# A change to a kernel

A Trainium2 kernel in raw Bass. Each change is traced through the code before it is run; then its result is given, and at the end why.

## The inputs

From the reference program:

~~~python
D_MODEL = 1024
BATCH = 1
SEQ = 512
DEPTH = 2
N_EVEN = (DEPTH + 1) // 2
N_ODD = DEPTH // 2
D_PLE = 256
D_FF = 4 * D_MODEL
DN_ALPHA = (2.0 * DEPTH) ** 0.25
DN_BETA = (8.0 * DEPTH) ** -0.25
LN_EPS = 1e-5
NEG = -1e30
A_HEADS = 4
A_DH = D_MODEL // 8
A_W = A_HEADS * A_DH
A_CONV = 4
A_CHUNK = 64
B_HEADS = 8
B_DH = 64
B_W = B_HEADS * B_DH
B_KV = 2
B_HPG = B_HEADS // B_KV
B_KVW = B_KV * B_DH
B_CMP_LEN = 32
B_CMP_STRIDE = 16
B_CMP_HID = 128
B_SEL_BLK = 64
B_SEL_N = 16
B_WIN = 512
B_QBLK = 64
C_HEADS = 8
C_DN = 128
C_DR = 64
C_DV = 128
C_QL = 512
C_KVL = 256
C_IDX_HEADS = 8
C_IDX_DH = 64
C_IDX_DR = 32
C_TOPK = 256
C_QBLK = 128
ROPE_BASE = 10000.0
EVEN_SIZES = (A_W, A_W, A_W, A_W, A_HEADS, A_HEADS, B_W, B_KVW, B_KVW, B_KVW, B_KVW, B_KVW, B_KVW, 3 * B_HEADS)
ODD_SIZES = (C_QL, C_KVL, C_DR, C_IDX_DH, C_IDX_HEADS)
D_MIX = D_MODEL
CHUNK = 128
A_GROUPS = 4
A_WIDTH = D_MIX // 4
A_HEAD = A_WIDTH // A_GROUPS
B_GROUPS = 4
B_WIDTH = D_MIX // 4
CONV_W = 3
def setup_inputs(seed=0):
    out = dict(first_inputs(seed))
    for name, value in second_inputs(seed + 1).items():
        if name != "x":
            out[name + "_2"] = value
    return out
def setup_inputs(seed=0):
    import zlib
    import numpy as np
    out = dict(_drawn_inputs(seed))
    spreads = {}
    factors = {'e_a_i_b': 8.0,
     'e_a_norm': 8.0,
     'e_b_cmp_pos': 8.0,
     'e_b_cmp_w1': 5.015,
     'e_b_cmp_w2': 2.897,
     'e_b_g_b': 8.0,
     'o_q_norm': 8.0,
     'o_kv_norm': 8.0,
     'o_ik_g': 8.0,
     'o_ik_b': 8.0}
    for name, (base, spread) in spreads.items():
        noise = np.random.default_rng([zlib.crc32(name.encode()), seed]).standard_normal(out[name].shape)
        drawn = base * np.exp(spread * noise) if base else spread * noise
        out[name] = __import__('jax').numpy.asarray(drawn.astype(out[name].dtype))
    for name, factor in factors.items():
        out[name] = (out[name] * factor).astype(out[name].dtype)
    return out
~~~

## The kernel

This version passes the check below. Parts that the changes do not touch are left out, as marked.

~~~python
from contextlib import ExitStack
import numpy as np
import concourse.bass as bass
from concourse import mybir
F = mybir.dt.float32
R = mybir.dt.float32r
B = mybir.dt.bfloat16
I32 = mybir.dt.int32
ACT = mybir.ActivationFunctionType
ALU = mybir.AluOpType
AX = mybir.AxisListType.X
T, D, DFF, DFF2 = 512, 1024, 4096, 2816
NT = T // 128
ALPHA = 4.0 ** 0.25
NEG = -1e30
SLOT = 2048
NRAW, NSPL, LOOK = 2, 2, 1
ODD_W = 904
C_ID, C_CM, C_CMT, C_CMP, C_TRI, C_SEL, C_INV, C_ROW = 0, 128, 256, 384, 512, 640, 1152, 1200
C_N = 1201
K_DEC, K_COS, K_SIN = 0, 2048, 2304
K_N = 2560
P_CONV, P_QN, P_KVN, P_CV2, P_GN, P_BS, P_POS = 0, 32, 36, 38, 50, 58, 66
P_GB, P_IKG, P_IKB, P_VN, P_IB, P_FB = 130, 154, 218, 282, 794, 795
P_N = 796
def flat(x):
    if x is None:
        return []
    if isinstance(x, list):
        return [t for y in x for t in flat(y)]
    return [x]
class Lane:
    def __init__(self, nc, eng, name):
        self.eng, self.name, self.sem, self.n, self.seen = eng, name, nc.alloc_semaphore(name), 0, {}
        self.work = []
    def need(self, *toks):
        best = {}
        for name, sem, v in flat(list(toks)):
            if v > self.seen.get(name, 0) and v > best.get(name, (None, 0))[1]:
                best[name] = (sem, v)
        for name, (sem, v) in best.items():
            self.eng.wait_ge(sem, v)
            self.seen[name] = v
    def sig(self, ins):
        self.n += 1
        ins.then_inc(self.sem, 1)
        return (self.name, self.sem, self.n)
    def on(self, needs, f, *a, **k):
        self.need(needs)
        self.work = self.sig(f(*a, **k))
        return self.work
    def last(self):
        return [(self.name, self.sem, self.n)] if self.n else []
class Dma:
    def __init__(self, nc, name):
        self.name, self.sem, self.n = name, nc.alloc_semaphore(name), 0
    def start(self, lane, needs, out, in_):
        lane.need(needs)
        lane.eng.dma_start(out, in_).then_inc(self.sem, 16)
        self.n += 16
        return (self.name, self.sem, self.n)
    def tok(self):
        return (self.name, self.sem, self.n)
class Banks:
    def __init__(self, nc, pe):
        self.t = [nc.alloc_psum_tensor(f"bank{i}", [128, 512], F) for i in range(8)]
        self.free, self.held, self.i, self.pe = [[] for _ in range(8)], [False] * 8, 0, pe
    def get(self):
        for _ in range(8):
            b = self.i
            self.i = (b + 1) % 8
            if not self.held[b]:
                self.held[b] = True
                self.pe.need(self.free[b])
                return b
        raise RuntimeError("no PSUM bank is free")
    def put(self, b, *toks):
        assert self.held[b]
        self.free[b], self.held[b] = flat(list(toks)), False
class Weights:
    def __init__(self, nc, sp, ac, dv, po, plan):
        self.nc, self.sp, self.ac, self.dv, self.po, self.plan = nc, sp, ac, dv, po, plan
        self.raw = [nc.alloc_sbuf_tensor(f"wraw{i}", [128, SLOT], F) for i in range(NRAW)]
        self.hi = [nc.alloc_sbuf_tensor(f"whi{i}", [128, SLOT], R) for i in range(NSPL)]
        self.lo = [nc.alloc_sbuf_tensor(f"wlo{i}", [128, SLOT], R) for i in range(NSPL)]
        self.dma = [Dma(nc, f"s_w{i}") for i in range(NRAW)]
        self.rawfree, self.splfree = [[] for _ in range(NRAW)], [[] for _ in range(NSPL)]
        self.ready, self.i, self.ahead, self.loaded = {}, 0, 0, 0
        self.arrived, self.quick, self.used, self.whole = {}, 0, set(), ("cmp",)
    def load(self, end=None):
        while self.loaded < (end or len(self.plan)) and (self.loaded < NRAW or self.loaded - NRAW in self.used):
            j = self.loaded
            _, ap = self.plan[j]
            kt, c = ap.shape[1], ap.shape[2]
            r = j % NRAW
            dst = self.raw[r][:, 0:kt * c].rearrange("p (k c) -> p k c", c=c)
            self.arrived[j] = self.dma[r].start(self.sp, self.rawfree[r], dst, ap)
            self.loaded += 1
    def split(self):
# ... lines 100 to 109 left out
        t = self.ac.sig(self.nc.scalar.activation(hi, raw, ACT.Copy))
        m = n // 2 if self.quick or j == 0 else n
        u = []
        for lane, eng, c in ((self.po, self.nc.gpsimd, slice(0, m)), (self.dv, self.nc.vector, slice(m, n))):
            if c.start < c.stop:
                lane.need(needs, t)
                u.append(lane.sig(eng.tensor_tensor(lo[:, c], raw[:, c], hi[:, c].bitcast(F), ALU.subtract)))
        self.quick = max(0, self.quick - 1)
        self.ready[j] = [t, u]
        self.free(j, [t, u])
    def free(self, j, toks):
        self.rawfree[j % NRAW] = toks
        self.used.add(j)
        self.load()
    def prepare(self):
        while self.ahead <= min(self.i + LOOK, len(self.plan) - 1):
            self.split()
    def get(self, tag, later=0):
        j = self.i + later
        assert self.plan[j][0] == tag, (self.plan[j][0], tag)
        self.prepare()
        kt, c = self.plan[j][1].shape[1:]
        s = j % NSPL
        view = [x[s][:, 0:kt * c].rearrange("p (k c) -> p k c", c=c) for x in (self.hi, self.lo)]
        return view[0], view[1], self.ready[j]
    def get_raw(self, tag):
        j = self.i
        assert self.plan[j][0] == tag and tag in self.whole
        self.prepare()
        kt, c = self.plan[j][1].shape[1:]
        return self.raw[j % NRAW][:, 0:kt * c].rearrange("p (k c) -> p k c", c=c), self.arrived[j]
    def done(self, tok):
        j = self.i
        self.i += 1
        if self.plan[j][0] in self.whole:
            self.free(j, [tok])
        else:
            self.splfree[j % NSPL] = [tok]
def build(nc, I, out):
    PE, DV, AC = Lane(nc, nc.tensor, "s_pe"), Lane(nc, nc.vector, "s_dv"), Lane(nc, nc.scalar, "s_ac")
    PO, SP = Lane(nc, nc.gpsimd, "s_po"), Lane(nc, nc.sync, "s_sp")
    V, A, G, M = nc.vector, nc.scalar, nc.gpsimd, nc.tensor
    banks = Banks(nc, PE)
    bk = banks.t
    def barrier():
        every = [PE.last(), DV.work, AC.work, PO.work]
        for lane in (DV, AC, PO):
            lane.need(every)
    def kview(name, idx=None):
        ap = I[name] if idx is None else I[name][idx]
        return ap.rearrange("(k p) c -> p k c", p=128)
    plan = []
    def add_fm(tag, v, c0, c1, step=256):
        for c in range(c0, c1, step):
            plan.append((tag, v[:, :, c:min(c + step, c1)]))
    def k_parts(nk):
        return [(k, min(k + 4, nk)) for k in range(0, nk, 4)]
    def add_tm(tag, v, c0, c1):
        nk = v.shape[1]
        for c in range(c0, c1, 512):
            for k, kn in k_parts(nk):
                plan.append((tag, v[:, k:kn, c:min(c + 512, c1)]))
    def chunks(n):
        return [(a, min(a + 8, n)) for a in range(0, n, 8)]
# ... lines 174 to 183 left out
    def plan_mlp(i):
        v1, v2 = kview("mlp_w1", i), kview("mlp_w2", i)
        for a, b in chunks(DFF // 128):
            add_fm("up", v1, a * 128, b * 128)
            add_tm("down", v2[:, a:b, :], 0, D)
        add_tm("ple", kview("ple_w", i), 0, D)
        add_tm("gate", kview("ple_gate_w", i), 0, D)
    def plan_glu(g, u, d, l):
        vg, vu, vd = kview(g, l), kview(u, l), kview(d, l)
        for a, b in chunks(DFF2 // 128):
            for c in range(a, b, 2):
                add_fm("glu", vg, c * 128, c * 128 + 256)
                add_fm("glu", vu, c * 128, c * 128 + 256)
            add_tm("down", vd[:, a:b, :], 0, D)
# ... lines 198 to 215 left out
    def sb(name, shape, dt=F):
        return nc.alloc_sbuf_tensor(name, shape, dt)
# ... lines 218 to 229 left out
    W = Weights(nc, SP, AC, DV, PO, plan)
# ... lines 231 to 236 left out
    def load_inputs(stage):
        W.load(1)
        for n in range(4):
            s_xt[n].start(SP, [], stage[:, 2 * n:2 * n + 2, :], I["xT"][n * 256:(n + 1) * 256, :].rearrange("(k p) t -> p k t", p=128))
        W.load(2)
        s_c.start(SP, [], con[:, :], I["con"])
        s_c.start(SP, [], par[:, :], I["par"])
        s_x.start(SP, [], h[:, :, :], I["x"].rearrange("(t p) d -> p t d", p=128))
    def load_rest():
        for lane in (DV, AC, PE, PO):
            lane.need(s_c.tok())
        DV.on([], V.tensor_copy, idb[:, :], ident)
        DV.on([], V.memset, eps[:, 0:1], 1e-5)
        AC.need(DV.on([], V.memset, eps[:, 1:2], 1e-6))
        PE.need(DV.on([], V.tensor_copy, cmb[:, :, :], con[:, C_CM:C_CM + 384].rearrange("p (a b) -> p a b", b=128)))
    def split_out(bank, dst, i, cols=slice(0, T), scale=None, needs=None, width=T):
        src = bk[bank][:, 0:width]
        hi, lo = dst[0][:, i, cols], dst[1][:, i, cols]
        if scale is None:
            t = AC.on([PE.last(), needs], A.activation, hi, src, ACT.Copy)
            u = DV.on([t, needs], V.tensor_tensor, lo, src, hi.bitcast(F), ALU.subtract)
        else:
            t = AC.on([PE.last(), needs], A.activation, hi, src, ACT.Copy, scale=scale)
            u = DV.on([t, needs], V.scalar_tensor_tensor, lo, src, scale, hi.bitcast(F), ALU.mult, ALU.subtract)
        return [t, u]
    def mm3(o, lh, ll, rh, rl, start, stop):
        M.matmul(o, lh, rh, start=start, stop=False)
        M.matmul(o, lh, rl, start=False, stop=False)
        return M.matmul(o, ll, rh, start=False, stop=stop)
    def fm_slots(tag, slots, src, nk=8, need=None):
        def product(w, m, b, cols):
            wh, wl, ready = w
            PE.need(ready)
            for k in range(nk):
                if need:
                    PE.need(need[k])
                i = mm3(bk[b][:, cols], wh[:, k, m * 128:m * 128 + 128], wl[:, k, m * 128:m * 128 + 128],
                        src[0][:, k, cols], src[1][:, k, cols], k == 0, k == nk - 1)
            return PE.sig(i)
        if pending or moved:
            two, slots = slots[:2], slots[2:]
            got = [{} for _ in two]
            turn(0)
            turn(1)
            for p in range(2):
                for x, (f, n, use) in enumerate(two):
                    w = W.get(tag, x if p == 0 else 0)
                    turned(2 * p)
                    turned(2 * p + 1)
                    for m in range(n):
                        if p == 0:
                            got[x][m] = banks.get()
                        t = product(w, m, got[x][m], slice(256 * p, 256 * p + 256))
                        if p == 0 and m == 0:
                            turn(2 + x)
                    if p:
                        W.done(t)
                        W.prepare()
                        for m in range(n):
                            use(f + m, got[x][m])
        for f, n, use in slots:
            w = W.get(tag)
            for m in range(n):
                b = banks.get()
                t = product(w, m, b, slice(0, T))
                use(f + m, b)
            W.done(t)
    def fm(tag, c0, c1, step, src, use, nk=8, need=None):
        fm_slots(tag, [(c // 128, min(step, c1 - c) // 128, use) for c in range(c0, c1, step)], src, nk, need)
    def fm_units(tag, c0, c1, step, src, use, nk=8):
        for c in range(c0, c1, step):
            wh, wl, ready = W.get(tag)
            PE.need(ready)
            for m in range(0, min(step, c1 - c), 128):
                b = banks.get()
                for k in range(nk):
                    i = mm3(bk[b][:, :], wh[:, k, m:m + 128], wl[:, k, m:m + 128], src[0][:, k, :], src[1][:, k, :],
                            k == 0, k == nk - 1)
                t = PE.sig(i)
                if m + 128 >= min(step, c1 - c):
                    W.done(t)
                    W.prepare()
                use((c + m) // 128, b)
                yield
    def tm_units(tag, c0, c1, step, src, use, nk=8):
        for c in range(c0, c1, step):
            wh, wl, ready = W.get(tag)
            PE.need(ready)
            n = min(step, c1 - c)
            for tt in range(NT):
                turned(tt)
                s = slice(tt * 128, tt * 128 + 128)
                b = banks.get()
                for k in range(nk):
                    i = mm3(bk[b][:, 0:n], src[0][:, k, s], src[1][:, k, s], wh[:, k, 0:n], wl[:, k, 0:n],
                            k == 0, k == nk - 1)
# ... lines 333 to 338 left out
    def run(units):
        for _ in units:
            pass
    def tm(tag, c0, c1, src, use, nk=8, need=None, early=False, turns=True):
        def part(w, k, kn, tt, b, n):
            wh, wl, ready = w
            PE.need(ready)
            if turns:
                turned(tt)
            s = slice(tt * 128, tt * 128 + 128)
            for kk in range(k, kn):
                if need:
                    PE.need(need[kk])
                i = mm3(bk[b][:, 0:n], src[0][:, kk, s], src[1][:, kk, s],
                        wh[:, kk - k, :], wl[:, kk - k, :], kk == 0, kk == nk - 1)
            return PE.sig(i)
        for c in range(c0, c1, 512):
            n = min(512, c1 - c)
            if early and c + 512 >= c1:
                W.quick = 4
                k1 = k_parts(nk)[0][1]
# ... lines 360 to 403 left out
    def turn(tt):
        finish_norm(tt)
        if tt in pending and norm["kind"] != "final":
            src, needs = pending.pop(tt)
            moved[tt] = turn_tile(src, tt, needs)
            norm["z", tt % 2] = PE.last()
    def turned(tt):
        turn(tt)
        PE.need(moved.pop(tt, []))
    def next_norm(kind, *names):
        tok = []
        for n, row in enumerate(names):
            tok = s_gb.start(PO, norm.get("free"), gb[:, n, :], row.to_broadcast([128, D]))
        norm.update(kind=kind, gains=tok)
    def stats_part(tt, c):
        if norm["kind"] != "none":
            DV.on([DV.last()], V.bn_stats, st[:, tt, c // 512, :], h[:, tt, c:c + 512])
        if c == 0 and tt == NT - 1:
            AC.on([], A.activation, rs[:, 15:16], eps[:, 0:1], ACT.Sqrt)
    def norm_tile(tt):
# ... lines 424 to 429 left out
        if kind == "ln":
            t = AC.on([t], A.activation, r, var, ACT.Sqrt, bias=eps[:, 0:1])
        else:
            t = DV.on([t], V.scalar_tensor_tensor, var, mean, mean, var, ALU.mult, ALU.add)
            t = AC.on([t], A.activation, r, var, ACT.Sqrt, bias=eps[:, 1:2])
        u = None
# ... lines 436 to 442 left out
    def finish_norm(tt):
# ... lines 444 to 448 left out
        if kind == "ln":
            t = DV.on([t, u], V.scalar_tensor_tensor, x, x, r, gb[:, 1, :], ALU.mult, ALU.add)
            pending[tt] = (x, t)
        else:
            if kind != "final" and tt - 2 in pending:
                turned(tt - 2)
            z = x if kind == "final" else zt[0][:, tt % 2, :]
            t = DV.on([t, norm["gains"], norm.get(("z", tt % 2))], V.scalar_tensor_tensor, z, x, r, gb[:, 0, :], ALU.mult, ALU.mult)
            pending[tt] = (z, t)
# ... lines 458 to 460 left out
    def to_fm(src, nf, needs, scale=None, f0=0, dst=None):
# ... lines 462 to 464 left out
        for f in range(nf):
# ... lines 466 to 468 left out
            PE.sig(i)
            toks = split_out(b, dst, f0 + f, scale=None if scale is None else scale(f))
            banks.put(b, toks)
        PE.need(toks)
        return toks
    def group_stats(x, n, eps_):
        for i in range(n):
            ap, need = x(i)
            t = DV.on([need], V.bn_stats, st[:, i, 0, :], ap)
            t = DV.on([t], V.bn_aggr, mv[:, i, :], st[:, i, 0:1, :])
        r = rs[:, 0:n]
        t = DV.on([t], V.tensor_scalar_add, r, mv[:, 0:n, 1], eps_)
        t = AC.on([t], A.activation, r, r, ACT.Sqrt)
        return DV.on([t], V.reciprocal, r, r)
    def residual(scale_h, scale_y, final=False):
        def use(tt, c, n, b):
            x, y = h[:, tt, c:c + n], bk[b][:, 0:n]
            if scale_h is not None:
                t = DV.on([PE.last()], V.scalar_tensor_tensor, x, x, scale_h, y, ALU.mult, ALU.add)
            else:
                t = DV.on([PE.last()], V.scalar_tensor_tensor, x, y, scale_y, x, ALU.mult, ALU.add)
            banks.put(b, t)
            if final:
                updated(tt, c)
        return use
    def updated(tt, c):
        stats_part(tt, c)
        if c == 512:
            norm_tile(tt)
    def mlp_block(i, after):
        with ExitStack() as sc:
            def tmp(name, shape, dt=F):
                return sc.enter_context(nc.sbuf_tensor(f"{name}_m{i}", shape, dt))
# ... lines 502 to 505 left out
            pr = tmp("pr", [128, 2, T])
            tp = s_p.start(PO, [], pr[:, :, :], I["pT"][i].rearrange("(k p) t -> p k t", p=128))
            free = {"n": 0, "t": [[], [], []]}
            ut, ufree = {}, []
            parts = chunks(DFF // 128)
            tables = rotary_tables(tmp) if i == 0 else iter(())
            for q, (a, b_) in enumerate(parts):
                def up(f, b):
                    s = free["n"] % 3
                    free["n"] += 1
                    t = AC.on([PE.last(), free["t"][s]], A.activation, tb[:, s, :], bk[b][:, :], ACT.Relu)
                    banks.put(b, t)
                    t = DV.on([t], V.tensor_tensor, tb[:, s, :], tb[:, s, :], tb[:, s, :], ALU.mult)
                    w = AC.on([t, ufree], A.activation, uh[:, f % 8, :], tb[:, s, :], ACT.Copy)
                    x = DV.on([w], V.tensor_tensor, ul[:, f % 8, :], tb[:, s, :], uh[:, f % 8, :].bitcast(F), ALU.subtract)
                    free["t"][s] = ut[f % 8] = [w, x]
                    if q in (1, 2):
                        next(tables, None)
                fm("up", a * 128, b_ * 128, 256, (xh, xl), up)
                tm("down", 0, D, (uh, ul), residual(ALPHA if q == 0 else None, 1.0, q == len(parts) - 1), nk=b_ - a, need=ut,
                   early=q == len(parts) - 1)
                ufree[:] = PE.last()
# ... lines 528 to 534 left out
            def ple(tt, c, n, b):
                banks.put(b, AC.on([PE.last()], A.activation, pb[:, tt, c:c + 512], bk[b][:, :], ACT.Copy))
# ... lines 537 to 540 left out
            def gate(tt, c, n, b):
                if c == 0 and tt == 0:
                    next_norm(*after)
                x, s = h[:, tt, c:c + 512], sg[:, tt, :]
                t = AC.on([PE.last(), gt.get(tt)], A.activation, s, bk[b][:, :], ACT.Sigmoid)
                banks.put(b, t)
                t = DV.on([t], V.tensor_tensor, s, s, pb[:, tt, c:c + 512], ALU.mult)
                gt[tt] = DV.on([t], V.tensor_tensor, x, x, s, ALU.add)
                updated(tt, c)
            tm("gate", 0, D, (xh, xl), gate, early=True)
            barrier()
    def glu_block(l, which, after):
        with ExitStack() as sc:
            def tmp(name, shape, dt=F):
                return sc.enter_context(nc.sbuf_tensor(f"{name}_g{l}{which}", shape, dt))
# ... lines 556 to 562 left out
                def gate(f, b):
                    s = free["n"] % 4
                    free["n"] += 1
                    t = AC.on([PE.last(), free["t"][s]], A.activation, tb[:, s, :], bk[b][:, :], ACT.Silu)
                    banks.put(b, t)
                    sil[f] = (s, t)
                def up(f, b):
                    s, t = sil[f]
                    t = DV.on([t, PE.last()], V.tensor_tensor, tb[:, s, :], tb[:, s, :], bk[b][:, :], ALU.mult)
                    banks.put(b, t)
                    i = f - a
                    w = AC.on([t, ufree], A.activation, uh[:, i, :], tb[:, s, :], ACT.Copy)
                    x = DV.on([w], V.tensor_tensor, ul[:, i, :], tb[:, s, :], uh[:, i, :].bitcast(F), ALU.subtract)
                    free["t"][s] = ut[i] = [w, x]
# ... lines 577 to 582 left out
    def softmax_attention(P, PT, nm, items, npt=3, bg=None):
        trans, prod, state = {}, {}, {}
        N = len(items)
        def first(n):
            it = items[n]
            b = banks.get()
            nk = it["scores"](bk[b])
            pt = PE.last()
            t = DV.on([pt, state[n - 4][1] if n >= 4 else None], V.tensor_reduce, nm[:, n % 4:n % 4 + 1], bk[b][:, 0:nk],
                      AX, ALU.max, negate=True)
            e = AC.on([t, trans.get(n - 3)], A.activation, P[:, n % 3, 0:nk], bk[b][:, 0:nk], ACT.Exp,
                      bias=nm[:, n % 4:n % 4 + 1], accum_out=it["rowsum"])
            banks.put(b, e)
            state[n] = (nk, e)
# ... lines 597 to 625 left out
        for n in range(N + 3):
# ... lines 627 to 632 left out
            if 0 <= n - 3 < N:
                third(n - 3)
    def rope(lane, eng, x, o, c, s, t, needs, heads, half):
        x1, x2 = x[:, :, 0:half], x[:, :, half:2 * half]
        o1, o2 = o[:, :, 0:half], o[:, :, half:2 * half]
        cb = c.unsqueeze(1).to_broadcast([128, heads, half])
        sb_ = s.unsqueeze(1).to_broadcast([128, heads, half])
        a = lane.on(needs, eng.tensor_tensor, t[:, 0], x1, cb, ALU.mult)
        b = lane.on([], eng.tensor_tensor, t[:, 1], x2, sb_, ALU.mult)
        d = lane.on([a, b], eng.tensor_tensor, o1, t[:, 0], t[:, 1], ALU.subtract)
        a = lane.on([d], eng.tensor_tensor, t[:, 0], x1, sb_, ALU.mult)
        b = lane.on([], eng.tensor_tensor, t[:, 1], x2, cb, ALU.mult)
        return lane.on([a, b], eng.tensor_tensor, o2, t[:, 0], t[:, 1], ALU.add)
    def even_mixer():
        with ExitStack() as sc:
            def tmp(name, shape, dt=F, s=None):
                return (s or sc).enter_context(nc.sbuf_tensor(f"{name}_e", shape, dt))
# ... lines 650 to 669 left out
            P = tmp("P", [128, 4, T])
            PT = tmp("PT", [128, 4, T])
# ... lines 672 to 681 left out
            def use(i, b):
                if i < 4:
                    banks.put(b, AC.on([PE.last()], A.activation, bq[:, i, :], bk[b][:, :], ACT.Copy, scale=0.125))
                else:
                    banks.put(b, AC.on([PE.last()], A.activation, kvT[:, i - 4, :], bk[b][:, :], ACT.Copy))
# ... lines 687 to 729 left out
            def use_vs(tt, c, n, b):
                src = bk[b][:, 0:256].rearrange("p (a g d) -> p a g d", a=2, g=2)
                t = AC.on([PE.last()], A.activation, vsw[:, tt, :, :, 0, :], src, ACT.Copy)
                banks.put(b, t)
                PO.on([t], G.tensor_copy, vsw[:, tt, :, :, 1, :], vsw[:, tt, :, :, 0, :])
# ... lines 735 to 747 left out
            def use_qk(i, b):
                i -= 10
                p = bk[b]
                r = PT_e[:, (i % 2) * 512:(i % 2 + 1) * 512]
                t = DV.on([PE.last(), accf[i % 2]], V.tensor_scalar, r, p[:, :], cv[:, i, 3:4], None, ALU.mult)
                for j in (2, 1, 0):
                    s = 3 - j
                    t = DV.on([t], V.scalar_tensor_tensor, r[:, s:], p[:, 0:T - s], cv[:, i, j:j + 1], r[:, s:], ALU.mult, ALU.add)
                banks.put(b, t)
                silu()
                conv.append((i, r, t))
            def silu():
                if conv:
                    i, r, t = conv.pop()
                    accf[i % 2] = AC.on([t], A.activation, qk[:, i, :], r, ACT.Silu)
            W.quick = 6
            def hidden(j):
                w, ready = W.get_raw("cmp")
                blk, t = win[j]
                PE.need([ready, t])
                b = banks.get()
                for k in range(16):
                    i = M.matmul(bk[b][0:64, 0:128], blk[:, k, :], w[:, k, :], start=(k == 0), stop=(k == 15))
                t = PE.sig(i)
                W.done(t)
                W.prepare()
                return b, t
            def activate(b, t):
                t = AC.on([t], A.activation, hw, bk[b][0:64, 0:128], ACT.Gelu_apprx_tanh)
                banks.put(b, t)
                return t
            def hidden_features(t):
                PE.need(t)
                b = banks.get()
                t = PE.on([], M.transpose, bk[b][:, 0:64], hw, ident[0:64, 0:64])
                t = DV.on([t], V.tensor_copy, hc[:, :], bk[b][:, 0:64])
                banks.put(b, t)
                return t
# ... lines 786 to 811 left out
            E = kvT[:, 0:2, :]
            DV.need([PE.last(), t_gts])
            AC.need([PE.last(), tgc, win[0][1], win[1][1]])
            def use_vo(tt, c, n, b):
                p = bk[b][:, 0:256]
                if c < 2816:
                    o = (c - 2304) // 128
                    t = AC.on([PE.last()], A.activation, vx[:, tt, o:o + 2, 0:128], p.rearrange("p (h d) -> p h d", d=128), ACT.Copy)
                else:
                    g = og[:, tt, c - 2816:c - 2560]
                    t = AC.on([PE.last()], A.activation, g, p, ACT.Sigmoid)
                    DV.on([t], V.tensor_tensor, g, g, an[:, c - 2816:c - 2560], ALU.mult)
                banks.put(b, t)
            off = [0, 512, 896, 1152]
            products, later = [], []
            def pair_yb(cols):
                hi, lo, y = xh[:, 4:8, cols], xl[:, 4:8, cols], yb[:, :, cols]
                a = AC.on([AC.last(), DV.last(), PE.last()], A.activation, hi, y, ACT.Copy)
                later.append([a, DV.on([a], V.tensor_tensor, lo, y, hi.bitcast(F), ALU.subtract)])
# ... lines 831 to 891 left out
            def memory():
                yield from fm_units("e_qk", 1792, 2304, 256, (xh, xl), use_qk)
                silu()
                yield from tm_units("e_vo", 2304, 3328, 256, (xh, xl), use_vo)
                products.append(True)
                yield from memory_units()
# ... lines 898 to 914 left out
            N = len(items)
# ... lines 916 to 970 left out
            def third(n):
# ... lines 972 to 977 left out
                for k in range(0, nk, 128):
                    w = min(128, nk - k)
                    lhs = vc[0:31, g, :, :] if br == 0 else vsw[:, k // 128, br - 1, g, :, :]
                    rhs = PT[0:w, (n % 2) * 2 + k // 256, k % 256 * 2:k % 256 * 2 + 256]
                    ins = M.matmul(o[:, 0:256], lhs, rhs, start=(br == 0), stop=(br == 2 and k + 128 >= nk))
                t = prod[n] = PE.sig(ins)
                f, s = 2 * g + j, slice(q * 128, q * 128 + 128)
                if br == 2 and q == NT - 1:
                    assert products
                    for r, c in ((slice(0, 64), slice(0, 128)), (slice(64, 128), slice(128, 256))):
# ... lines 988 to 995 left out
            for n in range(N + 2):
                if n < N:
                    first(n)
                next(units, None)
                if n < N:
                    scale(n)
                if n >= 12 and n % 3 == 0:
                    next(units, None)
                if 0 <= n - 1 < N:
                    second(n - 1)
# ... lines 1006 to 1015 left out
    def rotary_tables(tmp):
        posi, posf, ang = tmp("posi", [128, NT], I32), tmp("posf", [128, NT]), tmp("ang", [128, 3, NT, 48])
        t = s_pos.start(PO, [], posi[:, :], I["positions"])
        t = DV.on([t], V.tensor_copy, posf[:, :], posi[:, :])
        t = DV.on([t], V.tensor_tensor, ang[:, 0], posf[:, :].unsqueeze(2).to_broadcast([128, NT, 48]),
# ... lines 1021 to 1023 left out
        for n in range(2):
            yield
            t = DV.on([t], V.tensor_scalar, ang[:, 1], ang[:, 0], 1.0 / (2 * np.pi), 0.25 if n == 0 else 0.0, ALU.mult, ALU.add)
            t = DV.on([t], V.tensor_scalar, ang[:, 1], ang[:, 1], big, None, ALU.add)
            t = DV.on([t], V.tensor_scalar, ang[:, 1], ang[:, 1], big, None, ALU.subtract)
            yield
            t = DV.on([t], V.scalar_tensor_tensor, ang[:, 2], ang[:, 1], -c1, ang[:, 0], ALU.mult, ALU.add)
            t = DV.on([t], V.scalar_tensor_tensor, ang[:, 2], ang[:, 1], -c2, ang[:, 2], ALU.mult, ALU.add)
            t = DV.on([t], V.scalar_tensor_tensor, ang[:, 2], ang[:, 1], -c3, ang[:, 2], ALU.mult, ALU.add)
            yield
            if n == 0:
# ... lines 1035 to 1039 left out
    def odd_mixer():
        with ExitStack() as sc:
            def tmp(name, shape, dt=F):
                return sc.enter_context(nc.sbuf_tensor(f"{name}_o", shape, dt))
# ... lines 1044 to 1052 left out
            X = tmp("X", [128, 5, T])
# ... lines 1054 to 1073 left out
            def use(tt, c, n, b):
                got[tt, c] = AC.on([PE.last()], A.activation, z[:, tt, c:c + n], bk[b][:, 0:n], ACT.Copy)
                banks.put(b, got[tt, c])
                if c == 0:
                    DV.on([got[tt, c]], V.bn_stats, st[:, tt, 0, :], z[:, tt, 0:512])
            def root(tt, slot, t):
                i = slot * 4 + tt
                mean, var, r = mv[:, i, 0:1], mv[:, i, 1:2], rs[:, i:i + 1]
                t = DV.on([t], V.bn_aggr, mv[:, i, :], st[:, i, 0:1, :])
                t = DV.on([t], V.scalar_tensor_tensor, var, mean, mean, var, ALU.mult, ALU.add)
                t = AC.on([t], A.activation, r, var, ACT.Sqrt, bias=eps[:, 0:1])
                return t
            def scale_rows(tt, lo, hi, slot, t):
                i = slot * 4 + tt
                r = rs[:, i:i + 1]
                t = DV.on([t], V.reciprocal, r, r)
                return DV.on([t], V.tensor_scalar, z[:, tt, lo:hi], z[:, tt, lo:hi], r, None, ALU.mult)
# ... lines 1091 to 1108 left out
            x = DV.on([x], V.tensor_tensor, ik, ik, par[:, P_IKG:P_IKG + 64].unsqueeze(1).to_broadcast([128, NT, 64]), ALU.mult)
            t_ik = DV.on([x], V.tensor_tensor, ik, ik, par[:, P_IKB:P_IKB + 64].unsqueeze(1).to_broadcast([128, NT, 64]), ALU.add)
            def rope_all(lane, eng, x, o_, c, s_, t_, needs, half):
                x1, x2 = x[:, :, 0:half], x[:, :, half:2 * half]
                a = lane.on(needs, eng.tensor_tensor, t_[:, 0], x1, c, ALU.mult)
                b = lane.on([], eng.tensor_tensor, t_[:, 1], x2, s_, ALU.mult)
                d = lane.on([a, b], eng.tensor_tensor, o_[:, :, 0:half], t_[:, 0], t_[:, 1], ALU.subtract)
                a = lane.on([d], eng.tensor_tensor, t_[:, 0], x1, s_, ALU.mult)
                b = lane.on([], eng.tensor_tensor, t_[:, 1], x2, c, ALU.mult)
                return lane.on([a, b], eng.tensor_tensor, o_[:, :, half:2 * half], t_[:, 0], t_[:, 1], ALU.add)
            t = rope_all(DV, V, ik, kk[:, :, 1, 0:64], cs[:, 0, :, 32:48], cs[:, 1, :, 32:48], rsc[:, :, 0:4, 0:16], [t_cs, t_ik], 16)
            t = DV.on([t], V.tensor_copy, kk[:, :, 1, 32:64], ik[:, :, 32:64])
            t_ki = DV.on([t], V.tensor_copy, kk[:, :, 1, 64:128], kk[:, :, 1, 0:64])
            t = rope_all(PO, G, z[:, :, 768:832], kk[:, :, 0, 0:64], cs[:, 0, :, 0:32], cs[:, 1, :, 0:32], rsp[:, :, 0:4, :], [t_cs, t_z], 32)
            t_kr = PO.on([t], G.tensor_copy, kk[:, :, 0, 64:128], kk[:, :, 0, 0:64])
            def turn_keys(n, dst, t):
                PE.need(t)
                b = banks.get()
                for tt in range(NT):
                    i = M.transpose(bk[b][:, tt * 128:(tt + 1) * 128], kk[:, tt, n, :], ident)
                t = PE.sig(i)
                t = AC.on([t], A.activation, dst[:, :], bk[b][:, :], ACT.Copy)
                banks.put(b, t)
                return t
# ... lines 1133 to 1135 left out
            def turn_query(dst, tt, src, t, sc_):
                PE.need(t)
                b = banks.get()
                for f in range(4):
                    i = M.transpose(bk[b][:, f * 128:(f + 1) * 128], src[:, f * 128:(f + 1) * 128], ident)
                t = PE.sig(i)
                x = got["q", tt] = AC.on([t], A.activation, dst[:, :, tt * 128:(tt + 1) * 128],
                                         bk[b][:, :].rearrange("p (f t) -> p f t", f=4), ACT.Copy, scale=sc_)
                banks.put(b, x)
                return t
            def index_query(tt, c, n, b):
                e = tt % 2
                if tt > 1:
                    turn_index_query(tt - 2)
                t = AC.on([PE.last(), rf[e]], A.activation, rt[:, e, :], bk[b][:, :], ACT.Copy)
                banks.put(b, t)
                x = rt[:, e, :].rearrange("p (h d) -> p h d", d=64)
                y = ro[:, e, :].rearrange("p (h d) -> p h d", d=64)
                t = rope(DV, V, x[:, :, 0:32], y[:, :, 0:32], cs[:, 0, tt, 32:48], cs[:, 1, tt, 32:48],
                         rsc[:, :, :, 0:16], [t, t_cs, DV.last(), ro_f[e]], 8, 16)
                rf[e] = DV.on([], V.tensor_copy, y[:, :, 32:64], x[:, :, 32:64])
            def turn_index_query(tt):
                ro_f[tt % 2] = turn_query(qi, tt, ro[:, tt % 2, :], rf[tt % 2], 1.0)
            t_q = {}
            def query(tt, c, n, b):
                t_q[tt] = AC.on([PE.last()], A.activation, z[:, tt, 0:512], bk[b][:, :], ACT.Copy)
                banks.put(b, t_q[tt])
                if tt < 2:
                    rotate(tt)
            def rotate(tt):
                e = tt % 2
                x = z[:, tt, 0:512].rearrange("p (h d) -> p h d", d=64)
                y = rq[e].rearrange("p (h d) -> p h d", d=64)
                t_q[tt] = rope(PO, G, x, y, cs[:, 0, tt, 0:32], cs[:, 1, tt, 0:32], rsp[:, :, :, :],
                               [t_q[tt], t_cs, PO.work, rq_f[e], rf], 8, 32)
            def turn_rotated(tt):
                rq_f[tt % 2] = turn_query(qr, tt, rq[tt % 2], t_q[tt], scale)
                if tt + 2 < NT:
                    rotate(tt + 2)
            def use_qn(i, b):
                banks.put(b, AC.on([PE.last()], A.activation, qn[:, i, :], bk[b][:, :], ACT.Copy, scale=scale))
# ... lines 1177 to 1193 left out
                    wh, wl, ready = W.get("o_uv")
                    PE.need(ready)
                    for tt in range(NT):
                        s = slice(tt * 128, tt * 128 + 128)
                        b = banks.get()
                        for k in range(2):
                            i = mm3(bk[b][:, :], xh[:, 4 + k, s], xl[:, 4 + k, s], wh[:, k, :], wl[:, k, :], k == 0, k == 1)
                        t = PE.sig(i)
                        if tt == NT - 1:
                            W.done(t)
                        banks.put(b, AC.on([t], A.activation, va[:, tt, c:c + 512], bk[b][:, :], ACT.Copy))
                        if tt % 2:
                            yield
            def work():
                for i, _ in enumerate(fm_units("o_qn", 0, 1024, 512, (xh, xl), use_qn, nk=4)):
                    if i % 2:
                        turn_rotated(i // 2)
                    yield
                yield from key_units()
                yield from value_units()
            units = work()
            run(tm_units("o_tm", 512, 1024, 512, (xh, xl), index_query, nk=4))
            for tt, _ in enumerate(tm_units("o_tm", 0, 512, 512, (xh, xl), query, nk=4)):
                if tt < 2:
                    turn_index_query(tt + 2)
            ts = []
            for tt in range(NT):
                t = DV.on([t_z], V.bn_stats, st[:, 4 + tt, 0, :], z[:, tt, 512:768])
                ts.append(root(tt, 1, t))
            t_kv = [scale_rows(tt, 512, 768, 1, ts[tt]) for tt in range(NT)]
            t_kiT = turn_keys(1, kiT, t_ki)
            next(units)
            to_fm(lambda t, f: z[:, t, 512 + f * 128:512 + (f + 1) * 128], 2, [t_kv, PE.last()], f0=4,
                  scale=lambda f: par[:, P_KVN + f:P_KVN + f + 1])
            turn_keys(0, krT, t_kr)
            PE.need([t_kiT, got["q", 3]])
            rlf = [[], []]
            ti, t_mb = {}, {0: t_mb0}
            DV.need([PE.last(), AC.last()])
            def index_scores(q):
                n = (q + 1) * 128
                acc = isc[q]
                for hh in range(8):
                    ps = slice((hh % 2) * 64, (hh % 2) * 64 + 64)
                    b = banks.get()
                    t = PE.on([], M.matmul, bk[b][:, 0:n], qi[ps, hh // 2, q * 128:(q + 1) * 128], kiT[ps, 0:n], start=True, stop=True)
                    r = rl[:, hh % 2, 0:n]
                    t = AC.on([t, rlf[hh % 2]], A.activation, r, bk[b][:, 0:n], ACT.Relu)
                    banks.put(b, t)
                    w = wi[:, q, hh:hh + 1]
                    if hh == 0:
                        t = DV.on([t], V.tensor_scalar, acc, r, w, None, ALU.mult)
                    else:
                        t = DV.on([t, ti[q]], V.scalar_tensor_tensor, acc, r, w, acc, ALU.mult, ALU.add)
                    rlf[hh % 2] = ti[q] = t
                    yield
                d = acc[:, n - 128:n]
                ti[q] = DV.on([t], V.tensor_tensor, d, d, con[:, C_CM:C_CM + 128], ALU.add)
            def best_keys(q, c):
                n = (q + 1) * 128
                full, left, top = isc[q], wkk[:, c, 0:n], m8[:, c, :]
                t = ti[q]
                for r in range(16):
                    t = DV.on([t], V.max, top, left if r else full)
                    if r < 15:
                        t = DV.on([t], V.match_replace, left, top, left if r else full, -3.0e38)
                        yield
                thr = top[:, 7:8]
                gt, e = rl[:, 0, 0:n], rl[:, 1, 0:n]
                t = DV.on([t], V.tensor_scalar, gt, full, thr, 0.0, ALU.is_gt, ALU.add, accum_out=cn[:, 0:1])
                t2 = DV.on([t], V.tensor_scalar, cn[:, 1:2], cn[:, 0:1], -1.0, 128.0, ALU.mult, ALU.add)
                t = DV.on([], V.tensor_scalar, e, full, thr, None, ALU.is_equal)
                t = DV.on([t, t_one], V.tensor_tensor_scan, left, one[:, :].to_broadcast([128, n]), e, 0.0, ALU.mult, ALU.add)
                t = DV.on([t, t2], V.scalar_tensor_tensor, left, left, cn[:, 1:2], e, ALU.is_le, ALU.mult)
                t = DV.on([t], V.tensor_tensor, gt, gt, left, ALU.add)
                t = DV.on([t], V.tensor_scalar, gt, gt, -1.0, 1e30, ALU.add, ALU.mult)
                d = gt[:, n - 128:n]
                t = DV.on([t], V.tensor_tensor, d, d, con[:, C_CM:C_CM + 128], ALU.min)
                t_mb[q] = DV.on([t], V.tensor_copy, mb[:, q, 0:n], gt)
                yield
            run(index_scores(1))
            best = best_keys(1, 0)
            for q in (2, 3):
                for hh, _ in enumerate(index_scores(q)):
                    next(best, None)
                    if hh % 4 == 3:
                        next(units)
            run(best)
            def two_at_once():
                a, b = best_keys(2, 0), best_keys(3, 1)
                for i, _ in enumerate(a):
                    if i % 1 == 0:
                        next(b)
                    yield
                yield from b
            best = two_at_once()
            for _ in units:
                for _ in range(1):
                    next(best, None)
            PE.need([AC.work, PO.work])
            AC.need(PO.work)
            ob = {}
            of = [[], []]
            items = []
            for q in range(NT):
                for hh in range(8):
                    ps = slice((hh % 2) * 64, (hh % 2) * 64 + 64)
                    def scores(bank, q=q, hh=hh, ps=ps):
                        n = (q + 1) * 128
                        s = slice(q * 128, q * 128 + 128)
                        while q not in t_mb:
                            next(best)
                        PE.need(t_mb[q])
                        M.matmul(bank[:, 0:n], qn[:, hh, s], kn[:, hh, 0:n], start=True, stop=False)
                        M.matmul(bank[:, 0:n], qr[ps, hh // 2, s], krT[ps, 0:n], start=False, stop=False)
                        PE.on([], M.matmul, bank[:, 0:n], idb[:, :], mb[:, q, 0:n], start=False, stop=True)
                        return n
                    it = dict(scores=scores, values=lambda k, hh=hh: va[:, k, hh * 128:(hh + 1) * 128], rowsum=rsum[:, q, hh:hh + 1],
                              out=lambda q=q, hh=hh: bk[ob[q, hh // 4]][:, (hh % 4) * 128:(hh % 4 + 1) * 128])
                    if hh == 0:
                        def before(q=q):
                            for n in range(2):
                                ob[q, n] = banks.get()
                        it["before"] = before
                    if hh == 7:
                        def after(q=q):
                            c = rsum[:, q, :]
                            x = DV.on([AC.last()], V.reciprocal, c, c)
                            for n in range(2):
                                y = o[:, q % 2, n * 512:(n + 1) * 512].rearrange("p (h d) -> p h d", d=128)
                                p = bk[ob[q, n]][:, :].rearrange("p (h d) -> p h d", d=128)
                                x = DV.on([x, PE.last(), of[q % 2]], V.tensor_tensor, y, p,
                                          c[:, 4 * n:4 * n + 4].unsqueeze(2).to_broadcast([128, 4, 128]), ALU.mult)
                                banks.put(ob[q, n], x)
                            pending[q] = (o[:, q % 2, :], x)
                            if q:
                                turned(q - 1)
                                of[(q - 1) % 2] = PE.last()
                        it["after"] = after
                    items.append(it)
            def bg(n):
                next(best, None)
            softmax_attention(P, PT, nm, items, npt=2, bg=bg)
            barrier()
# ... lines 1338 to 1340 left out
    def layer_mixer(l):
        with ExitStack() as sc:
            def tmp(name, shape, dt=F):
                return sc.enter_context(nc.sbuf_tensor(f"{name}_x{l}", shape, dt))
# ... lines 1345 to 1350 left out
            PT = tmp("PT", [128, 2, 1280])
# ... lines 1352 to 1357 left out
            def use(i, b):
# ... lines 1359 to 1366 left out
                for j in (1, 0):
                    s = 2 - j
                    t = DV.on([t], V.scalar_tensor_tensor, yb[:, f, s:], zz[:, f, 0:T - s], cv[:, j, f:f + 1], yb[:, f, s:], ALU.mult, ALU.add)
                conv[f] = t
            fm("l_fm", 768, 1280, 256, (xh, xl), use)
            t_k2 = s_k2.start(PO, [PE.last(), DV.last(), AC.last()], k2[:, :], I["con2"])
            t_ws = s_ws.start(PO, [], wsr[:, :, :], I["wsT"][l].rearrange("g s t -> s g t"))
            next_norm("rms", I["ffn2_norm_2"][l:l + 1, :])
            def use_g(tt, c, n, b):
                banks.put(b, AC.on([PE.last()], A.activation, uv[:, tt, :], bk[b][:, :], ACT.Gelu_apprx_tanh))
# ... lines 1377 to 1385 left out
            def token_mix():
                PE.need(t_uv)
                for g in range(4):
                    b = banks.get()
                    o = bk[b][:, 0:256].rearrange("p (n d) -> p n d", d=64)
                    t = PE.on([], M.matmul, o, wsr[:, g, :], uv[:, :, 256 + g * 64:256 + (g + 1) * 64], start=True, stop=True)
                    t = DV.on([t], V.scalar_tensor_tensor, ya[:, :, g * 64:(g + 1) * 64], o,
                              par[:, P_BS + 4 * l + g:P_BS + 4 * l + g + 1], uv[:, :, g * 64:(g + 1) * 64], ALU.add, ALU.mult)
                    banks.put(b, t)
                return t
# ... lines 1396 to 1398 left out
            def turn_qk(tt, c, e, t):
                PE.need(t)
                b = banks.get()
                for f in range(4):
                    i = M.transpose(bk[b][:, f * 128:(f + 1) * 128], ro[:, e, f * 128:(f + 1) * 128], ident)
                t = ro_f[e] = PE.sig(i)
                dst = qk[:, c * 4:c * 4 + 4, tt * 128:(tt + 1) * 128]
                got["qk"] = AC.on([t], A.activation, dst, bk[b][:, :].rearrange("p (f t) -> p f t", f=4), ACT.Copy)
                banks.put(b, got["qk"])
            def use_r(tt, c, n, b):
# ... lines 1409 to 1420 left out
                elif c == 2:
# ... lines 1422 to 1424 left out
                    banks.put(b, got["v"])
                else:
                    got["g"] = AC.on([PE.last()], A.activation, gs[:, tt, :], bk[b][:, :], ACT.Silu)
                    banks.put(b, got["g"])
# ... lines 1429 to 1434 left out
            def scores(hh):
                for s in range(NT):
                    b = banks.get()
                    n = T - s * 128
                    t = PE.on([], M.matmul, bk[b][:, 0:n], qk[:, 4 + hh, s * 128:(s + 1) * 128], qk[:, hh, s * 128:T], start=True, stop=True)
                    pts[hh] = DV.on([t, ro_f, done.get(hh - 2)], V.scalar_tensor_tensor, PT[:, hh % 2, off[s]:off[s] + n], bk[b][:, 0:n],
                                    128 ** -0.5, k2[:, K_DEC + hh * 512:K_DEC + hh * 512 + n], ALU.mult, ALU.mult)
                    banks.put(b, pts[hh])
# ... lines 1443 to 1459 left out
            def gated(hh):
                b, r = ob[hh], rs[:, hh * 4:hh * 4 + 4]
                t = DV.on([got[hh]], V.reciprocal, r, r)
                for q in range(NT):
                    i = hh * 4 + q
                    t = DV.on([t], V.tensor_scalar, ret[:, hh % 2, q, :], bk[b][:, q * 128:(q + 1) * 128], mv[:, i, 0:1], rs[:, i:i + 1],
                              ALU.subtract, ALU.mult)
                banks.put(b, t)
                g = gs[:, :, hh * 128:(hh + 1) * 128]
                got[hh] = DV.on([t, got["g"]], V.tensor_tensor, g, g, ret[:, hh % 2, :, :], ALU.mult)
            def use_gate(i, b):
                f = i - 4
                conv[f] = DV.on([PE.last(), conv[f]], V.tensor_tensor, yb[:, f, :], yb[:, f, :], bk[b][:, :], ALU.mult)
                banks.put(b, conv[f])
# ... lines 1474 to 1481 left out
            gated(1)
            next(units)
            values(2)
            gated(2)
# ... lines 1486 to 1489 left out
            def turn_feature(f, src, t, scale=None):
                PE.need(t)
                b = banks.get()
                for tt in range(NT):
                    i = M.transpose(bk[b][:, tt * 128:(tt + 1) * 128], src(tt), ident)
                PE.sig(i)
                need[f] = split_out(b, (xh, xl), f, scale=scale)
                banks.put(b, need[f])
# ... lines 1498 to 1506 left out
    def finish():
        for tt in range(NT):
            src, t = pending.pop(tt)
            s_out.start(SP, t, out[tt * 128:(tt + 1) * 128, :], src)
        SP.need(s_out.tok())
# ... lines 1512 to 1516 left out
    z2 = nc.alloc_sbuf_tensor("zt", [128, 2, D], F)
    zt.append(z2)
    mlp_block(1, ("rms", f1[0:1, :]))
    for l in range(2):
        glu_block(l, 1, ("rms", mx[l:l + 1, :]))
        layer_mixer(l)
        glu_block(l, 2, ("rms", f1[1:2, :]) if l == 0 else ("final", I["final_norm_2"]))
    finish()
    assert W.i == len(plan)
# ... lines 1526 to 1591 left out
def kernel(**inputs):
    import concourse.bacc as _bacc
    from concourse.bass_utils import run_bass_kernel_spmd as _run
    arrays = layout(inputs)
    nc = _bacc.Bacc("TRN2", target_bir_lowering=False, num_devices=1)
    args = {n: nc.dram_tensor("in_" + n, a.shape, mybir.dt.from_np(a.dtype), kind="ExternalInput").ap() for n, a in arrays.items()}
    out = nc.dram_tensor("out", (T, D), F, kind="ExternalOutput").ap()
    build(nc, args, out)
    r = _run(nc, [{"in_" + n: a for n, a in arrays.items()}], core_ids=[0])
    return r.results[0]["out"].reshape(1, T, D)
~~~

## The check

Each version is built for the chip and then run in the instruction-level simulator with its race detector on. The run must end, and the outputs must be finite and agree with the reference within bounds. A version can fail by a data race, a semaphore race, a deadlock, NaN or inf, wrong values, a read of memory that it has not written, or a refusal by the build. The simulator fills memory that was never written with NaN and refuses most reads of bytes that still belong to an earlier tile.

## Change 1, to the kernel above

~~~diff
--- before.py
+++ after.py
@@ -287,7 +287,7 @@
                         if p == 0:
                             got[x][m] = banks.get()
                         t = product(w, m, got[x][m], slice(256 * p, 256 * p + 256))
-                        if p == 0 and m == 0:
+                        if p == 0 and x != m:
                             turn(2 + x)
                     if p:
                         W.done(t)
@@ -1233,6 +1233,7 @@
             def index_scores(q):
                 n = (q + 1) * 128
                 acc = isc[q]
+                lane, eng = (PO, G) if q == 3 else (DV, V)
                 for hh in range(8):
                     ps = slice((hh % 2) * 64, (hh % 2) * 64 + 64)
                     b = banks.get()
@@ -1242,9 +1243,9 @@
                     banks.put(b, t)
                     w = wi[:, q, hh:hh + 1]
                     if hh == 0:
-                        t = DV.on([t], V.tensor_scalar, acc, r, w, None, ALU.mult)
+                        t = lane.on([t], eng.tensor_scalar, acc, r, w, None, ALU.mult)
                     else:
-                        t = DV.on([t, ti[q]], V.scalar_tensor_tensor, acc, r, w, acc, ALU.mult, ALU.add)
+                        t = lane.on([t, ti[q]], eng.scalar_tensor_tensor, acc, r, w, acc, ALU.mult, ALU.add)
                     rlf[hh % 2] = ti[q] = t
                     yield
                 d = acc[:, n - 128:n]
~~~

### Trace

1. The hunks, in order:
 - Hunk 1, `fm_slots`: the guard for `turn(2 + x)` goes from `m == 0` to `x != m`. It touches the issue point of the tile transposes and their banks.
 - Hunk 2, `index_scores`: it picks `lane, eng = (PO, G)` for q == 3, else `(DV, V)`.
 - Hunk 3: the `tensor_scalar` and the seven `scalar_tensor_tensor` updates of `acc = isc[3]` move to GpSimd. They read `rl[:, hh % 2, 0:512]` and `wi[:, 3, hh]`, and they signal s_po. The last add of the causal mask stays on DV.

2. Hunk 1 by hand, with step 256, so n = 2. For x=0, m=0 issues no turn and m=1 issues turn(2). For x=1, m=0 issues turn(3) and m=1 does not. Each tile is still turned once. Could a turn be lost with a slot of another width? Pass p=1 calls `turned(2)` and `turned(3)` before its products, and `turned` begins with `turn(tt)`, so none is lost.

3. Banks in hunk 1: at turn(2) two product banks are held instead of one, and at turn(3) three are held, as before. At most four banks of eight are held by products, which leaves room for transposes. The `use` calls come in p=1, after every product of that slot. Nothing fails here.

4. Operands on GpSimd: `r` is `rl`, which `A.activation` fills from the bank. `banks.put(b, t)` follows the Relu, so GpSimd never sees PSUM. `con` and `par` are not involved, and `w` is a [128,1] column. The Trainium skill's list of GpSimd operations does not say whether `scalar_tensor_tensor` is accepted there; that stays a small residual risk of a refusal.

5. Does PO lack the earlier `DV.need([PE.last(), AC.last()])` for the bytes of `isc[3]`? PO waits on the Relu. At q=3, hh=0 the Relu waits on `rlf[0]`, the DV token of q=2, hh=6, which stands behind that DV wait in DV's chain. The order reaches PO transitively. Successive PO updates wait on `ti[q]`, their own completed token.

6. Consumers of `acc`: `ti[q] = DV.on([t], ...)` takes the PO token of hh=7, and `best_keys(3, 1)` starts from `ti[3]`. The Relu reuse of `rl` waits on `rlf[hh % 2]`, now PO tokens. These edges hold.

7. Who else uses `rl`? `best_keys` has `gt, e = rl[:, 0, 0:n], rl[:, 1, 0:n]`, written by DV. `best = best_keys(1, 0)` is advanced once after each yield of `index_scores(2)` and `index_scores(3)`. Its yields: call 1 does r=0, call 8 does r=7 (q=2, hh=7), call 9 does r=8 (q=3, hh=0), and call 15 does r=14 (q=3, hh=6). Call 16, at q=3, hh=7, does r=15 and then runs straight into the tail.

8. What orders the tail behind the q=3 readers? `gt` is written with `DV.on([t], V.tensor_scalar, gt, ...)`, where t is the token of the r=15 `V.max`. That max waits on the r=14 `match_replace`, also DV. `e` is written with `DV.on([], ...)` after the DV wait for t2. None of these carries an s_po or s_ac value for hh=6 or 7. Before the change, the hh=7 update was itself a DV instruction that waited on the hh=7 Relu, and the chain of DV tokens finished it before `gt` and `e`.

9. Could another DV wait cover it? The wait on PO's hh=7 token belongs to the mask add, which `index_scores(3)` issues only when resumed, after call 16. `next(units)` at hh=7 also comes after `next(best)`. The one at hh=3 was issued before the hh=6 and hh=7 Relus and cannot wait on their later counts.

10. The conflict in bytes (n = 256): DV writes `rl[:, 1, 0:256]`, while the hh=7 Relu on ACT writes `rl[:, 1, 0:512]` and the PO update reads it. Likewise DV writes `rl[:, 0, 0:256]` while the hh=6 PO update may be reading it. The Trainium skill's overview states that the engines are independent and order only through semaphores. No semaphore orders these pairs.

11. Deadlock: in `index_scores(3)` every PO wait is on an already issued Relu or PO's own earlier token, and every Relu wait is on an already issued matmul, PO or DV token, so no cycle arises.

12. Weighing: hunk 1 is harmless. The dropped DV-to-`rl` ordering is unordered in the program itself, whatever the timing, so the race detector should report it before values are compared. A build refusal of the GpSimd operation is the only earlier rival and has no support on the lines. The forecast is a data race on `rl`.

Verdict before the run: it fails with a data race (chance of passing: 4 in 100).

### Result

The version was refused by the build.

~~~text
ValueError: I-7966: Engine Pool is invalid for TensorScalarPtr instruction. Must be DVE. A scalar_tensor_tensor runs only on the Vector engine (DVE), and the compiler refuses the program. Use nc.vector.scalar_tensor_tensor
  line 1516, in build: odd_mixer()
  line 1278, in odd_mixer: for hh, _ in enumerate(index_scores(q)):
  line 1248, in index_scores: t = lane.on([t, ti[q]], eng.scalar_tensor_tensor, acc, r, w, acc, ALU.mult, ALU.add)
  line 50, in on: self.work = self.sig(f(*a, **k))
~~~

## Trying a fix

The build refuses `scalar_tensor_tensor` on Pool: line 1248 builds it in `index_scores(3)`, called from line 1278. Hunk 2 makes `eng` G for q == 3, and hunk 3 sends the update there at hh = 1, after the hh = 0 `tensor_scalar` was accepted. Step 4 kept this only as a small risk. The repair must supply the multiply and add on GpSimd without the fused form: `tensor_scalar` scales `r` in place and `tensor_tensor` adds it to `acc`. Returning the updates to DV would undo the move. The ordering fault of steps 7 to 10 is real too: call 16 of `best_keys(1, 0)` overwrites both halves of `rl` while the hh = 6 and hh = 7 updates may run. The write of `gt` must therefore wait on `rlf`; `e` follows it in DV's queue.

~~~diff
--- before.py
+++ after.py
@@ -1246,5 +1246,9 @@
                         t = lane.on([t], eng.tensor_scalar, acc, r, w, None, ALU.mult)
                     else:
-                        t = lane.on([t, ti[q]], eng.scalar_tensor_tensor, acc, r, w, acc, ALU.mult, ALU.add)
+                        if q == 3:
+                            t = PO.on([t], G.tensor_scalar, r, r, w, None, ALU.mult)
+                            t = PO.on([t, ti[q]], G.tensor_tensor, acc, acc, r, ALU.add)
+                        else:
+                            t = DV.on([t, ti[q]], V.scalar_tensor_tensor, acc, r, w, acc, ALU.mult, ALU.add)
                     rlf[hh % 2] = ti[q] = t
                     yield
@@ -1262,5 +1266,5 @@
                 thr = top[:, 7:8]
                 gt, e = rl[:, 0, 0:n], rl[:, 1, 0:n]
-                t = DV.on([t], V.tensor_scalar, gt, full, thr, 0.0, ALU.is_gt, ALU.add, accum_out=cn[:, 0:1])
+                t = DV.on([t, rlf], V.tensor_scalar, gt, full, thr, 0.0, ALU.is_gt, ALU.add, accum_out=cn[:, 0:1])
                 t2 = DV.on([t], V.tensor_scalar, cn[:, 1:2], cn[:, 0:1], -1.0, 128.0, ALU.mult, ALU.add)
                 t = DV.on([], V.tensor_scalar, e, full, thr, None, ALU.is_equal)
~~~

Both Pool operations have already been built in this kernel, and the product and sum keep their order. `rlf` holds the PO tokens of hh = 6 and hh = 7 when the tail is issued, and each stands behind its Relu, so `gt` and `e` come after all accesses to `rl`. Every new wait is on an issued instruction, so no cycle arises. The remaining risks are an alias of `isc` in left-out lines and a later refusal of the scalar operand on Pool; both look small. Chance of passing: 85 in 100.

The patched version passed the check.

The pass confirms that the build takes `tensor_scalar` and `tensor_tensor` on Pool, and that the version so patched has no race the check reports; it was not run on a chip. The patch cures the fault and keeps the q = 3 updates on GpSimd. It gives up the fused form: seven of the eight heads take two Pool instructions. No run tested the wait on `rlf` alone, so its need is argued from the code.

## Why change 1 failed

The rule that decides comes from the message: a `scalar_tensor_tensor` runs only on the Vector engine. Shapes, memory and semaphores play no part in the refusal. Before the change, `DV.on` with `V` protected the line.

The second rule is argued from the lines: a DV write of `rl` needs a wait that covers the last accesses by ACT and Pool. Before the change, the updates at hh = 6 and 7 were DV instructions that waited on their Relus.

On a chip. The build refuses this version, so no program exists and nothing reaches a chip.

The trace in hindsight. Step 4 went wrong. It came to the deciding call, left its legality open and called that "a small residual risk of a refusal". Step 12 then said that the rival "has no support on the lines". The printed kernel gave a hint, not a proof: every printed `scalar_tensor_tensor` is issued on `V`, while the printed Pool compute calls are `tensor_tensor` and `tensor_copy`.

Steps 7 to 10 count the yields correctly, and their missing order follows from the printed lines. The build stopped before the race detector could report it, so the verdict named a failure that this version never reached. The patched version orders `gt` behind `rlf`.

To carry over. When a change moves an instruction to another engine, settle whether that engine accepts this very instruction before tracing its order; for `scalar_tensor_tensor` the build allows only the Vector engine.
